# A change to a kernel

A Trainium2 kernel in raw Bass. Each change is traced through the code before it is run; then its result is given, and at the end why.

## The inputs

From the reference program:

~~~python
D_MODEL = 1024
BATCH = 1
SEQ = 256
DEPTH = 1
N_META = 16
EPS = 1e-6
BLOCK = 128
D_RNN = D_MODEL
RG_BLOCKS = 8
RG_BS = D_RNN // RG_BLOCKS
CONV_W = 4
RG_C = 8.0
MLA_HEADS = 16
Q_LORA = 384
KV_LORA = 256
QK_NOPE = 64
QK_ROPE = 32
V_DIM = 64
ROPE_BASE = 10000.0
PEER_HEADS = 8
PEER_NKEYS = 128
PEER_EXPERTS = PEER_NKEYS * PEER_NKEYS
PEER_QDIM = 256
PEER_TOPK = 16
IN_SIZES = (D_RNN, D_RNN, Q_LORA, KV_LORA, QK_ROPE, D_MODEL, D_MODEL)
IN_SPLITS = tuple(int(s) for s in np.cumsum(IN_SIZES)[:-1])
D_IN = int(sum(IN_SIZES))
DEPTH_2 = 2
N_A_LAYERS = DEPTH_2 // 2
N_B_LAYERS = DEPTH_2 - N_A_LAYERS
HEAD_DIM = 64
SB_HEADS = D_MODEL // HEAD_DIM
SWA_Q_HEADS = D_MODEL // HEAD_DIM
SWA_KV_HEADS = 4
SWA_GROUP = SWA_Q_HEADS // SWA_KV_HEADS
WINDOW = 128
Q_BLOCK = 128
D_FF = 2816
ROPE_THETA = 10000.0
RMS_EPS = 1e-6
FFN_RES_SCALE = 0.5
_drawn_inputs = setup_inputs
def setup_inputs(seed=0):
    out = dict(first_inputs(seed))
    for name, value in second_inputs(seed + 1).items():
        if name != "x":
            out[name + "_2"] = value
    return out
def setup_inputs(seed=0):
    import zlib
    import numpy as np
    out = dict(_drawn_inputs(seed))
    spreads = {}
    factors = {'norm1_g': 3.878,
     'rg_ba': 8.0,
     'rg_bx': 7.241,
     'q_norm_g': 7.607,
     'kv_norm_g': 7.747,
     'final_g': 4.714,
     'ffn1_norm_2': 4.788,
     'mix_norm_2': 3.901,
     'ffn2_norm_2': 5.967,
     'kv_norm_2': 8.0,
     'swa_sinks_2': 53.056,
     'final_norm_2': 8.289}
    for name, (base, spread) in spreads.items():
        noise = np.random.default_rng([zlib.crc32(name.encode()), seed]).standard_normal(out[name].shape)
        drawn = base * np.exp(spread * noise) if base else spread * noise
        out[name] = __import__('jax').numpy.asarray(drawn.astype(out[name].dtype))
    for name, factor in factors.items():
        out[name] = (out[name] * factor).astype(out[name].dtype)
    return out
~~~

## The kernel

This version passes the check below. Parts that the changes do not touch are left out, as marked.

~~~python
import numpy as np
import concourse.bass as bass
from concourse import mybir
from contextlib import ExitStack
F32 = mybir.dt.float32
F32R = mybir.dt.float32r
U32 = mybir.dt.uint32
ALU = mybir.AluOpType
ACT = mybir.ActivationFunctionType
AX = mybir.AxisListType
P = 128
D = 1024
C = D // P
S = 256
META = 16
T = S + META
# ... lines 17 to 20 left out
FF = 2816
NF = FF // P
FH = NF // 2
PH, NKEY, TOPK = 8, 128, 16
TAB = 1281
RAW = 4
# ... lines 27 to 31 left out
def ring_order():
# ... lines 33 to 41 left out
    first, width, pair, res, count, order, part, pairs_of = {}, {}, {}, {}, {}, [], {}, {}
    for name, blocks, cols, pairs in stages:
        first[name], width[name], pair[name], res[name], count[name] = b, cols, r, n, blocks
        order.append(name)
        part[name], pairs_of[name] = m, pairs
# ... lines 47 to 50 left out
    return first, width, pair, res, count, order, part, pairs_of
FIRST, WIDTH, PAIR, RES, BLOCKS, ORDER, PART, PAIRS_OF = ring_order()
END = FIRST[ORDER[-1]] + BLOCKS[ORDER[-1]]
NORMS = [("n1", C), ("cq", QL // P), ("ckv", KVL // P), ("n2", C), ("final1", 0), ("f0", C), ("mix0", C),
         ("f1", C), ("kv", C), ("f2", C), ("mix1", C), ("f3", C), ("final2", 0)]
# ... lines 56 to 61 stand in the diff
NV = sum(n for _, n in VECS)
class Chain:
    def __init__(self, eng, sem):
        self.eng, self.sem, self.n, self.off = eng, sem, 0, 0
    def link(self, ins):
        self.n += 1
        ins.then_inc(self.sem, 1)
        self.eng.wait_ge(self.sem, self.n + self.off)
    def loop(self, count, per, body):
        start = self.n
        with self.eng.Fori(0, count) as i:
            self.off = i * per
            body(i)
        self.off = 0
        assert self.n - start == per, (self.n - start, per)
        self.n = start + per * count
def program(nc, w, out, stop):
    ctx = ExitStack()
    with ctx:
        def sb(name, cols, dt=F32):
            return ctx.enter_context(nc.sbuf_tensor(name, [P, cols], dt))
        def sem(name):
            return ctx.enter_context(nc.semaphore(name))
# ... lines 85 to 87 left out
        xn_hi, xn_lo = sb("xn_hi", C * T, F32R), sb("xn_lo", C * T, F32R)
        op_hi, op_lo = sb("op_hi", 24 * S, F32R), sb("op_lo", 24 * S, F32R)
        h_all = sb("h_all", C * T)
        arena = sb("arena", 11520)
        half = sb("half", C * S)
        tmp = sb("tmp", 1088)
        acc = [sb(f"acc{i}", T) for i in range(2)]
# ... lines 95 to 98 left out
        vecs = sb("vecs", NV)
# ... lines 100 to 102 left out
        bank = [ctx.enter_context(nc.psum_tensor(f"bank{i}", [P, 512], F32)) for i in range(8)]
        def chunks(t, n, width, at=0):
            return t[:, at:at + n * width].rearrange("p (c t) -> p c t", t=width)
        h_t = chunks(h_all, C, T)
        hs = h_t[:, :, META:T]
        xf = [tmp[:, 0:T], tmp[:, T:2 * T]]
        sg = [tmp[:, 544:800], tmp[:, 800:1056]]
# ... lines 110 to 135 left out
        ones, ident, tri, swap = (tables[:, TAB + P * i:TAB + P * (i + 1)] for i in range(4))
        sb_mask, swa_mask = tables[:, 0:384], tables[:, 384:769]
        cos2, sin2 = tables[:, 769:769 + S], tables[:, 769 + S:TAB]
# ... lines 139 to 149 left out
        xq = (xn[0][:, :, 0:S], xn[1][:, :, 0:S])
        qk = chunks(arena, 2 * C, S)
        sv = chunks(arena, 2, D, 4096)
# ... lines 153 to 156 left out
        k_sh, v_sh, k_raw = chunks(arena, 2, S), chunks(arena, 2, S, 512), chunks(arena, 2, S, 1024)
        q_sw, q_half = chunks(arena, C, S, 2048), chunks(arena, C, S, 4096)
        sw_p = [arena[:, 6144 + 386 * n:6530 + 386 * n] for n in range(4)]
        sw_pt = [arena[:, 7688 + 384 * n:8072 + 384 * n] for n in range(2)]
        V_AT, at = {}, 0
# ... lines 162 to 164 left out
        def vec(name, c):
            return vecs[:, V_AT[name][0] + c:V_AT[name][0] + c + 1]
# ... lines 167 to 177 left out
        landed = [sem(f"landed{s}") for s in range(RAW)]
        hi_done, lo_done = sem("hi_done"), sem("lo_done")
        even_done, odd_done = sem("even_done"), sem("odd_done")
        act_read, dve_read = sem("act_read"), sem("dve_read")
        res_done = sem("res_done")
        part_done = sem("part_done")
        h_new = sem("h_new")
        ss_in, ss_done = sem("ss_in"), sem("ss_done")
        sd_done, rs_done = sem("sd_done"), sem("rs_done")
        xf_done, xhi_done, xlo_done = sem("xf_done"), sem("xhi_done"), sem("xlo_done")
# ... lines 188 to 200 left out
        dve_step, act_step = sem("dve_step"), sem("act_step")
        xt_ps, xt_read = sem("xt_ps"), sem("xt_read")
        q_done, q_read, key_done = sem("q_done"), sem("q_read"), sem("key_done")
        top_max, top_exp, expert_in = sem("top_max"), sem("top_exp"), sem("expert_in")
        gathered = [sem(f"gathered{s}") for s in range(4)]
# ... lines 206 to 212 stand in the diff
        tables2_in = sem("tables2_in")
        k_half, k_rot, q_swap, q_rot = sem("k_half"), sem("k_rot"), sem("q_swap"), sem("q_rot")
        sink_in = sem("sink_in")
# ... lines 216 to 230 stand in the diff
        def _(sp):
            sp.dma_start(h_t[:, :, :], w["x_t"]).then_inc(x_in, 16)
            sp.dma_start(tables[:, 0:960], w["tables1"]).then_inc(const_in, 16)
# ... lines 234 to 236 left out
            sp.dma_start(vecs[:, :], w["vecs"]).then_inc(const_in, 16)
            def load(name):
                src, cols = w[name], WIDTH[name]
                def body(k, i):
                    b = FIRST[name] + k
                    if b >= RAW:
                        sp.wait_ge(lo_done, b - RAW + 1 + 4 * i)
                    at = src[bass.ds(k + 4 * i, 1), :, :] if not isinstance(i, int) else src[k:k + 1, :, :]
                    sp.dma_start(raw[b % RAW][:, 0:cols], at.rearrange("a p n -> (a p) n"))\
                      .then_inc(landed[b % RAW], 16)
                each(sp, BLOCKS[name], body)
            for name in ORDER[:ORDER.index(stop) + 1]:
                load(name)
                if name == "pq":
                    sp.wait_ge(h_new, RES["out1"] + C)
                    sp.dma_start(tables[:, 0:TAB], w["tables2"]).then_inc(tables2_in, 16)
            sp.wait_ge(*((h_scaled, C) if stop == "pq" else (h_scaled, 2 * C) if stop == ORDER[-1] else (h_new, RES[stop] + C)))
            sp.dma_start(out, hs).then_inc(stored, 16)
            sp.wait_ge(stored, 16)
        @block.gpsimd
        def _(pool):
            pool.memset(eps[:, :], EPS).then_inc(pads, 1)
            pool.memset(xrp[:, :, 0:3], 0.0).then_inc(pads, 1)
            for part in ckvn:
                pool.memset(part[:, :, T:TP].bitcast(F32), 0.0).then_inc(pads, 1)
# ... lines 262 to 267 left out
            pool.wait_ge(ss_in, NORM["n2"] + 1)
# ... lines 269 to 279 left out
        def _(pe):
# ... lines 281 to 289 left out
            def even_free(r, i=0):
                if r >= 2:
                    pe.wait_ge(act_read, r - 1 + 4 * i)
            def odd_free(r, i=0):
                if r >= 2:
                    pe.wait_ge(dve_read, r - 1 + 4 * i)
            def pair_stage(name, x, n=T, norm=None, after=None):
                def body(k, i):
                    b, r = FIRST[name] + k, PAIR[name] + k
                    split_ready(name, k, i)
                    for c, free, done in ((0, even_free, even_done), (1, odd_free, odd_done)):
                        free(r, i)
# ... lines 302 to 307 stand in the diff
                    if after:
                        after(k)
# ... lines 310 to 318 stand in the diff
                    split_ready(name, k, i)
                    for c in range(2):
                        n = RES[name] + 2 * k + c
                        if n >= 2:
                            pe.wait_ge(h_new, n - 1 + 8 * i)
                        for kk in range(C):
                            if k == 0 and c == 0:
                                pe.wait_ge(*ready(kk))
                            last = mm3(bank[4 + n % 2][:, 0:S], tiles(b, C * c + kk), (x[0][:, kk, :], x[1][:, kk, :]),
                                       kk == 0, kk == C - 1)
                        last.then_inc(res_done, 1)
                each(pe, BLOCKS[name], body, per=2 * RAW)
# ... lines 331 to 334 left out
            for c in range(C):
# ... lines 336 to 339 left out
                mm3(bank[2 * (r % 2)][:, 0:T], tiles(FIRST["gates"], 2 * c), x).then_inc(even_done, 1)
                odd_free(r)
                mm3(bank[2 * (r % 2) + 1][:, 0:T], tiles(FIRST["gates"], 2 * c + 1), x).then_inc(odd_done, 1)
            pair_stage("lat", xn)
            pair_stage("gr", xs, n=S, after=lambda k: (norm_sum("cq", S), norm_sum("ckv", T)) if k == 1 else None)
            for k in range(4):
                split_ready("uq", k, 0)
                for c in range(4):
                    r = PAIR["uq"] + 2 * k + c // 2
                    (odd_free if c % 2 else even_free)(r)
                    for kk in range(3):
                        if k == 0 and c == 0:
                            pe.wait_ge(xlo_done, SPLIT0["cq"] + kk + 1)
# ... lines 353 to 445 left out
            def query_part(h, n):
                c, kk = n // C, n % C
# ... lines 448 to 473 left out
            for h in range(2):
                for n in range(2 * C):
                    if h == 0 and n < C:
                        pe.wait_ge(xlo_done, SPLIT0["n2"] + n + 1)
# ... lines 478 to 506 left out
            last.then_inc(y_back, 1)
            pe.wait_ge(peer_h, C)
            norm_sum("final1", S)
# ... lines 510 to 517 stand in the diff
                    c, part = k // 2, k % 2
                    n = RES[name] + c
                    split_ready(name, k, i)
                    if part == 0:
                        pe.wait_ge(h_new, n - 1 + 2 * i)
                    for t in range(FH):
                        kk = FH * part + t
                        if k < 2:
                            pe.wait_ge(in_lo, NF * f + kk + 1)
                        last = mm3(bank[4 + n % 2][:, 0:S], tiles(FIRST[name] + k, t),
                                   (inner[0][:, kk, :], inner[1][:, kk, :]), kk == 0, kk == NF - 1)
                    last.then_inc(res_done if part else part_done, 1)
                each(pe, BLOCKS[f"ffo{f}"], down, per=2 * RAW)
            def values_stage(name, blocks, width, per):
                parts = width // 512 or 1
                cols = min(width, 512)
                for k in range(blocks):
                    split_ready(name, k, 0)
                    b = FIRST[name] + k
                    for t in range(2):
                        for hf in range(parts):
# ... lines 539 to 541 left out
                            for kk in range(per):
                                ci = per * k + kk
                                at = width * kk + 512 * hf
                                last = mm3(bank[2 * (r % 2) + c][:, 0:cols],
                                           (xq[0][:, ci, P * t:P * t + P], xq[1][:, ci, P * t:P * t + P]),
                                           (w_hi[b % 2][:, at:at + cols], w_lo[b % 2][:, at:at + cols]),
                                           ci == 0, ci == C - 1)
                            if k == blocks - 1:
                                last.then_inc(odd_done if c else even_done, 1)
                    if k < blocks - 1:
                        last.then_inc(part_done, 1)
# ... lines 553 to 563 stand in the diff
                if h >= 4:
                    pe.wait_ge(z_mask, h - 3)
                rows_ = slice(base, base + 64)
                nc.tensor.matmul(four[h % 4][:, 0:S], qk[rows_, C + c, 0:P], qk[rows_, c, :], start=True, stop=True)
                nc.tensor.matmul(four[h % 4][:, S:S + P], qk[rows_, C + c, P:S], qk[rows_, c, P:S],
# ... lines 569 to 594 left out
            sb_values(H - 2)
            sb_values(H - 1)
            residual_stage("sbo", o2, lambda kk: (sbo_lo, kk + 1))
# ... lines 598 to 608 stand in the diff
                if k >= 2:
                    pe.wait_ge(q_rot, k - 1)
                for c in range(2):
                    last = nc.tensor.matmul(bank[4 + k % 2][:, S * c:S * c + S], swap, q_sw[:, 2 * k + c, :],
                                            start=True, stop=True)
                last.then_inc(q_swap, 1)
            pair_stage("sq", xq, n=S, norm="mix1", after=lambda k: swap_halves_of(k - 1) if k else None)
# ... lines 616 to 656 left out
        def _(act):
            chain = Chain(act, act_step)
            def round_block(b, cols, i=0):
                act.wait_ge(landed[b % RAW], 16 * (b // RAW + 1) + 16 * i)
                nc.scalar.activation(w_hi[b % 2][:, 0:cols], raw[b % RAW][:, 0:cols], ACT.Copy).then_inc(hi_done, 1)
            def done_of(name, k, i=0):
# ... lines 663 to 671 left out
                per = max(1, PAIRS_OF[name] // BLOCKS[name])
# ... lines 673 to 675 left out
            def round_next(name, k, i=0):
                b = FIRST[name] + k + 1
                if b >= END or (name == stop and k == BLOCKS[name] - 1 and isinstance(i, int)):
                    return
                nxt = name if k + 1 < BLOCKS[name] else ORDER[ORDER.index(name) + 1]
                if k >= 1 or not isinstance(i, int):
                    act.wait_ge(*done_of(name, k - 1, i))
                elif b >= 2:
                    prev = ORDER[ORDER.index(name) - 1]
                    act.wait_ge(*done_of(prev, BLOCKS[prev] - 1))
                round_block(b, WIDTH[nxt], i)
# ... lines 687 to 719 stand in the diff
                    copy(dst[0][:, c, 0:n], xf[c % 2][:, 0:n]).then_inc(xhi_done, 1)
            act.wait_ge(const_in, 80)
            act.wait_ge(pads, 1)
            lam = vecs[:, V_AT["lam"][0]:V_AT["lam"][0] + C]
            chain.link(nc.scalar.activation(lam_t[:, 0:C], lam, ACT.Abs))
            nc.scalar.activation(lam_t[:, 0:C], lam_t[:, 0:C], ACT.Exp, scale=-1.0).then_inc(lam_e, 1)
            round_block(0, TILE)
            norm_hi("n1", T, xn)
            def xr(k, i, ps):
                if k == 0:
                    act.wait_ge(pads, 2)
                copy(xrp[:, 2 * k, 3:3 + T], ps[:, 0:T]).then_inc(act_read, 1)
            def conv_parts(k):
                for c in (2 * k, 2 * k + 1):
                    act.wait_ge(conv_done, c + 1)
                    copy(conv[0][:, c, :], xc[:, c, :]).then_inc(conv_hi, 1)
# ... lines 736 to 739 left out
            for c in range(C):
                r = PAIR["gates"] + c
                act.wait_ge(even_done, r + 1)
                nc.scalar.activation(r_t[:, c, :], bank[2 * (r % 2)][:, 0:T], ACT.Sigmoid, bias=vec("ba", c))\
                  .then_inc(act_read, 1)
            act.wait_ge(dve_read, PAIR["lat"])
            nc.scalar.activation(i_t[:, :, :], i_t[:, :, :], ACT.Sigmoid).then_inc(lru_act, 1)
            def lat(k, i, ps):
                dst = (ckvf[:, 0, :], kr_raw, cqf[:, 1, :])[k]
                src = ps[:, 0:T] if k < 2 else ps[:, META:T]
                copy(dst, src).then_inc(act_read, 1)
# ... lines 751 to 864 left out
            def coefficient(n, s, i):
# ... lines 866 to 875 left out
                nc.scalar.activation(diag[s % 2], ident, ACT.Copy, scale=coef[:, 4 + s % 4:5 + s % 4]).then_inc(diag_done, 1)
            round_next("pq", 0)
            take_queries(0)
            for t in range(2):
                act.wait_ge(xt_ps, t + 1)
                copy(x_tok[:, t, 0:512], bank[4 + 2 * t][:, :]).then_inc(xt_read, 1)
# ... lines 882 to 884 left out
            for n in range(2 * PH):
# ... lines 886 to 901 left out
                if n > 0:
                    chain.loop(2, 8, lambda i: [coefficient(n, 8 + s, i) for s in range(4)])
                if n % 2 and n // 2 + 2 < PH:
                    round_next("pq", n // 2 + 2)
            for t in range(2):
                act.wait_ge(row_used, 16 * (2 * PH - 1 + t))
                copy(y_tok[:, t, 0:512], bank[4 + 2 * t][:, :]).then_inc(y_tok_act, 1)
# ... lines 909 to 938 stand in the diff
                chain.link(nc.scalar.activation(a, a, ACT.Exp))
                nc.scalar.activation(a, a, ACT.Ln, bias=1.0).then_inc(soft_in, 1)
# ... lines 941 to 947 left out
            def sb_take(m, i):
                act.wait_ge(sbo_done, 2 * m + 2 + 4 * i)
                copy(part(op_hi, S * m, S, i, 2 * S), bank[m % 2][:, 0:S]).then_inc(sbo_hi, 1)
# ... lines 951 to 955 left out
            sb_turn(0, 0)
            chain.loop(3, 4, lambda i: sb_turn(1, i))
# ... lines 958 to 973 stand in the diff
                src = sinks[:, h:h + 1] if isinstance(i, int) else soft[:, bass.ds(25 + h + 4 * i, 1)]
                copy(four[h % 4][:, P:P + 1], src).then_inc(sink_in, 1)
# ... lines 976 to 984 left out
            def sw_copy(h, i):
# ... lines 986 to 988 left out
                copy(sw_pt[h % 2], bank[6 + h % 2][:, 0:384]).then_inc(w_pt, 1)
                if h >= 2 and h % 2 == 0:
                    sw_take(h // 2 - 1, i)
            def sw_take(m, i):
                act.wait_ge(w_pv, 2 * m + 2 + 4 * i)
                copy(part(op_hi, S * m, S, i, 2 * S), bank[m % 2][:, 0:S]).then_inc(w_hi_o, 1)
# ... lines 995 to 1006 left out
            for h in range(H - 4, H):
                sw_exps(h, 0)
                if h + 2 < H:
                    sink(h + 2, 0)
# ... lines 1011 to 1018 stand in the diff
            v = nc.vector
            chain = Chain(dve, dve_step)
            link = chain.link
            def part(t, at, n, i=0, step=0):
                return t[:, at:at + n] if isinstance(i, int) else t[:, bass.ds(at + step * i, n)]
            def rest_of_block(b, cols, i=0):
                dve.wait_ge(hi_done, b + 1 + 4 * i)
                v.tensor_tensor(w_lo[b % 2][:, 0:cols], raw[b % RAW][:, 0:cols], w_hi[b % 2][:, 0:cols].bitcast(F32),
                                ALU.subtract).then_inc(lo_done, 1)
            def rest_next(name, k, i=0):
                b = FIRST[name] + k + 1
                if b >= END or (name == stop and k == BLOCKS[name] - 1 and isinstance(i, int)):
# ... lines 1031 to 1045 stand in the diff
                if c == 0:
                    ins = v.tensor_tensor(a, src, src, ALU.mult)
                else:
                    link(v.tensor_tensor(xf[0][:, 0:n], src, src, ALU.mult))
                    ins = v.tensor_tensor(a, a, xf[0][:, 0:n], ALU.add)
                if c == count - 1:
# ... lines 1052 to 1066 stand in the diff
                    v.tensor_tensor(dst[1][:, c, 0:n], whole(c), dst[0][:, c, 0:n].bitcast(F32), ALU.subtract)\
                     .then_inc(xlo_done, 1)
                for c in range(count):
# ... lines 1070 to 1077 stand in the diff
            def residual_stage(name, norm, scale=1.0):
# ... lines 1079 to 1108 stand in the diff
            link(v.tensor_scalar(z2, e, 2.0, None, ALU.add))
            link(v.reciprocal(z2, z2))
            link(v.tensor_tensor(z, z2, e, ALU.mult))
# ... lines 1112 to 1125 left out
            def xr(k, i, ps):
                v.tensor_copy(xrp[:, 2 * k + 1, 3:3 + T], ps[:, 0:T]).then_inc(dve_read, 1)
            def convolve(k):
                dve.wait_ge(act_read, PAIR["xr"] + k + 1)
                dve.wait_ge(dve_read, PAIR["xr"] + k + 1)
                dve.wait_ge(pads, 2)
                for c in (2 * k, 2 * k + 1):
                    y = xc[:, c, :]
                    link(v.tensor_scalar(y, xrp[:, c, 0:T], vec("cw0", c), vec("cb", c), ALU.mult, ALU.add))
                    for t in (1, 2, 3):
                        ins = v.scalar_tensor_tensor(y, xrp[:, c, t:t + T], vec(f"cw{t}", c), y, ALU.mult, ALU.add)
                        ins.then_inc(conv_done, 1) if t == 3 else link(ins)
# ... lines 1138 to 1161 left out
            def recurrence(k):
# ... lines 1163 to 1173 left out
                if k == 1:
                    dve.wait_ge(lru_act, 4)
                    link(v.tensor_tensor(i_t[:, :, :], i_t[:, :, :], r_t[:, :, :], ALU.mult))
                    for c in range(C):
                        ins = v.tensor_tensor_scan(xc[:, c, :], a_t[:, c, :], i_t[:, c, :], 0.0, ALU.mult, ALU.add)
# ... lines 1179 to 1192 left out
            for g in range(H // 8):
                ins = v.tensor_copy(kh[64:96, 8 * g:8 * g + 8, :],
# ... lines 1195 to 1352 left out
            def dot(n, s, i):
                q = 16 * n + s
                i4 = 0 if isinstance(i, int) else 4 * i
                turns = q // 4 + 1
# ... lines 1357 to 1385 left out
            for t in range(2):
                dve.wait_ge(row_used, 16 * (2 * PH - 1 + t))
                v.tensor_copy(y_tok[:, t, 512:D], bank[5 + 2 * t][:, :]).then_inc(y_tok_dve, 1)
# ... lines 1389 to 1391 left out
            for c in range(C):
                hc = hs[:, c, :]
                v.tensor_tensor(hc, hc, bank[c // 2][:, S * (c % 2):S * (c % 2) + S], ALU.add).then_inc(peer_h, 1)
                dve.wait_ge(peer_h, c + 1)
                link(v.tensor_tensor(xf[0][:, 0:S], hc, hc, ALU.mult))
                ins = v.tensor_tensor(a, a, xf[0][:, 0:S], ALU.add)
                ins.then_inc(ss_in, 1) if c == C - 1 else link(ins)
            def norm_in_place(name):
                j = NORM[name]
                a = acc[j % 2][:, 0:S]
                dve.wait_ge(sd_done, j + 1)
                v.reciprocal(a, a).then_inc(rs_done, 1)
                dve.wait_ge(rs_done, j + 1)
                for c in range(C):
                    v.scalar_tensor_tensor(hs[:, c, :], hs[:, c, :], vec(name, c), a, ALU.mult, ALU.mult).then_inc(h_scaled, 1)
# ... lines 1407 to 1442 stand in the diff
                dve.wait_ge(z_done, h + 1 + 4 * i)
                if h >= 4:
                    dve.wait_ge(w_done, h - 3 + 4 * i)
                link(v.scalar_tensor_tensor(zm[u], four[u][:, 0:384], SCALE, sb_mask, ALU.mult, ALU.add))
# ... lines 1447 to 1449 left out
            def exponents(h, i):
                u = h % 4
                dve.wait_ge(suf_done, h + 1 + 4 * i)
                v.tensor_tensor(zm[u], zm[u], bank[6 + u % 2][:, 0:384], ALU.subtract).then_inc(arg_done, 1)
            def softplus(h, i):
# ... lines 1455 to 1458 left out
                v.scalar_tensor_tensor(sp_t[u % 2], zm[u], 0.0, az[u % 2], ALU.max, ALU.add).then_inc(sp_done, 1)
            def sb_rest(m, i):
                dve.wait_ge(sbo_hi, m + 1 + 2 * i)
                v.tensor_tensor(part(op_lo, S * m, S, i, 2 * S), bank[m % 2][:, 0:S],
                                part(op_hi, S * m, S, i, 2 * S).bitcast(F32), ALU.subtract).then_inc(sbo_lo, 1)
# ... lines 1464 to 1478 left out
            sb_rest(H // 2 - 2, 0)
            sb_rest(H // 2 - 1, 0)
            residual_stage("sbo", "f1")
# ... lines 1482 to 1493 stand in the diff
                dve.wait_ge(k_half, 4)
                both = lambda x: x.unsqueeze(1).to_broadcast([P, 2, S])
                link(v.tensor_tensor(k_sh[:, :, :], k_sh[:, :, :], both(sin2), ALU.mult))
                link(v.tensor_tensor(k_raw[:, :, :], k_raw[:, :, :], both(cos2), ALU.mult))
# ... lines 1498 to 1505 stand in the diff
                swapped = bank[4 + k % 2].rearrange("p (c t) -> p c t", t=S)
                link(v.tensor_tensor(t, swapped, both(sin2), ALU.mult))
                link(v.tensor_tensor(q, q, both(cos2), ALU.mult))
                v.tensor_tensor(q, q, t, ALU.add).then_inc(q_rot, 1)
            def sq_in(k, i, ps):
# ... lines 1511 to 1517 stand in the diff
                s_ = four[u][:, 0:385]
                dve.wait_ge(sink_in, h + 1 + 4 * i)
                link(v.scalar_tensor_tensor(s_, s_, SCALE, swa_mask, ALU.mult, ALU.add))
# ... lines 1521 to 1532 left out
            def sw_rest(m, i):
                dve.wait_ge(w_hi_o, m + 1 + 2 * i)
                v.tensor_tensor(part(op_lo, S * m, S, i, 2 * S), bank[m % 2][:, 0:S],
                                part(op_hi, S * m, S, i, 2 * S).bitcast(F32), ALU.subtract).then_inc(w_lo_o, 1)
# ... lines 1537 to 1564 left out
def arrange(a):
# ... lines 1566 to 1589 left out
    for n in range(4):
        layer, which = n // 2, n % 2 + 1
        gate, up = np.split(a[f"ffn{which}_w_in_2"][layer], 2, axis=1)
# ... lines 1593 to 1596 left out
    w["qk"] = tiles_of(np.concatenate([q, k], axis=1), 2)
    w["sbv"] = v2.reshape(4, 2, P, D).transpose(0, 2, 1, 3).reshape(4, P, TILE)
    w["sbo"] = tiles_of(a["sb_w_o_2"][0], 2)
    kk, kv = np.split(a["kv_w_2"], 2, axis=1)
    w["kvk"] = tiles_of(kk, 2)
    w["kvv"] = rows_of(kv)[None]
    w["sq"] = tiles_of(a["swa_w_q_2"][0].reshape(D, H, 64)[:, HEAD_AT].reshape(D, D), 2)
    w["swo"] = tiles_of(a["swa_w_o_2"][0].reshape(H, 64, D)[HEAD_AT].reshape(D, D), 2)
# ... lines 1605 to 1620 left out
    before = np.where(p < p.T, f(0), no)
# ... lines 1622 to 1637 left out
~~~

## The check

Each version is built for the chip and then run in the instruction-level simulator with its race detector on. The run must end, and the outputs must be finite and agree with the reference within bounds. A version can fail by a data race, a semaphore race, a deadlock, NaN or inf, wrong values, a read of memory that it has not written, or a refusal by the build. The simulator fills memory that was never written with NaN and refuses most reads of bytes that still belong to an earlier tile. The race detector takes semaphore waits and drains, with what follows from them, as order. Queue order serves between TensorE's matmuls and transposes, except in the row-tile case below; on another engine it does not order a compute instruction's write after an earlier compute instruction's read, whatever the distance. It also counts as data races, when nothing orders them, two engines on one PSUM bank and 32-partition quadrant, reads included; two matmuls from different row tiles of one tiling mode into one bank and quadrant; and two Pool instructions in which different Q7 cores both read or both write the same 16 partitions, the cores being counted from each operand's start partition. A wait on an engine's compute instruction covers its earlier compute instructions. Most reads of SBUF or PSUM bytes last written under another tensor's name are refused, padding included.

## Change 1, to the kernel above

~~~diff
--- before.py
+++ after.py
@@ -56,6 +56,7 @@
 NORM = {name: j for j, name in enumerate([name for name, _ in NORMS if name != "f2"])}
 NORM["f2"] = NORM["kv"]
 SPLIT0 = {name: sum(c for _, c in NORMS[:j]) for j, (name, _) in enumerate(NORMS)}
+AFTER = ("f0", "mix0", "f1", "kv", "f2", "mix1", "f3")
 VECS = [("n1", C), ("cq", 3), ("ckv", 2), ("cw0", C), ("cw1", C), ("cw2", C), ("cw3", C), ("cb", C), ("ba", C),
         ("bx", C), ("lam", C), ("n2", C), ("final1", C), ("f0", C), ("f1", C), ("f2", C), ("f3", C), ("mix0", C),
         ("mix1", C), ("kv", C), ("final2", C)]
@@ -206,7 +207,9 @@
         dot_done, diag_done, row_used = sem("dot_done"), sem("diag_done"), sem("row_used")
         y_tok_act, y_tok_dve, y_back = sem("y_tok_act"), sem("y_tok_dve"), sem("y_back")
         peer_h, h_scaled = sem("peer_h"), sem("h_scaled")
+        gate_in, up_in = sem("gate_in"), sem("up_in")
         in_hi, in_lo = sem("in_hi"), sem("in_lo")
+        qk_scaled = sem("qk_scaled")
         z_done, z_mask, soft_in, sp_done = sem("z_done"), sem("z_mask"), sem("soft_in"), sem("sp_done")
         suf_done, arg_done, w_done, sbo_done = sem("suf_done"), sem("arg_done"), sem("w_done"), sem("sbo_done")
         sbo_hi, sbo_lo = sem("sbo_hi"), sem("sbo_lo")
@@ -216,15 +219,18 @@
         w_sc, w_mask, w_exp, w_p = sem("w_sc"), sem("w_mask"), sem("w_exp"), sem("w_p")
         w_tr, w_pt, w_pv, w_hi_o, w_lo_o = sem("w_tr"), sem("w_pt"), sem("w_pv"), sem("w_hi_o"), sem("w_lo_o")
         stored = sem("stored")
-        def each(eng, n, body, tail=0, per=RAW):
-            turns = (n - tail) // per
+        def each(eng, n, body, tail=0, per=RAW, peel=False):
+            first = RAW if peel else 0
+            for k in range(first):
+                body(k, 0)
+            turns = (n - tail - first) // per
             if turns >= 2:
                 with eng.Fori(0, turns) as i:
-                    for u in range(per):
+                    for u in range(first, first + per):
                         body(u, i * (per // RAW) if per > RAW else i)
             else:
                 turns = 0
-            for k in range(per * turns, n):
+            for k in range(first + per * turns, n):
                 body(k, 0)
         block = ctx.enter_context(nc.Block())
         @block.sync
@@ -302,6 +308,8 @@
                         o = bank[2 * (r % 2) + c][:, 0:n]
                         for kk in range(C):
                             if norm and k == 0 and c == 0:
+                                if norm in AFTER and norm != "f2" and kk == C - 1:
+                                    norm_sum(norm, S)
                                 pe.wait_ge(xlo_done, SPLIT0[norm] + kk + 1)
                             last = mm3(o, tiles(b, C * c + kk), (x[0][:, kk, :], x[1][:, kk, :]), kk == 0, kk == C - 1)
                         last.then_inc(done, 1)
@@ -310,9 +318,12 @@
                 each(pe, BLOCKS[name], body, per=2 * RAW)
             def norm_sum(name, n):
                 j = NORM[name]
+                a, o = acc[j % 2], bank[6 + j % 2]
                 pe.wait_ge(ss_in, j + 1)
-                nc.tensor.matmul(bank[6 + j % 2][:, 0:n], ones, acc[j % 2][:, 0:n], start=True, stop=True)\
-                  .then_inc(ss_done, 1)
+                if name in ("mix0", "kv"):
+                    for t in range(2):
+                        nc.tensor.matmul(o[:, S + t:S + t + 1], a[:, P * t:P * t + P], ones[:, 0:1], start=True, stop=True)
+                nc.tensor.matmul(o[:, 0:n], ones, a[:, 0:n], start=True, stop=True).then_inc(ss_done, 1)
             def residual_stage(name, x, ready):
                 def body(k, i):
                     b = FIRST[name] + k
@@ -510,8 +521,6 @@
             if stop == "pq":
                 return
             def swiglu(f, norm):
-                if norm != "f2":
-                    norm_sum(norm, S)
                 pair_stage(f"ffi{f}", xq, n=S, norm=norm)
                 def down(k, i):
                     name = f"ffo{f}"
@@ -553,11 +562,11 @@
             swiglu(0, "f0")
             if stop == "ffo0":
                 return
-            norm_sum("mix0", S)
             pair_stage("qk", xq, n=S, norm="mix0")
             values_stage("sbv", 4, D, 2)
             pe.wait_ge(act_read, PAIR["sbv"] + 2)
             pe.wait_ge(dve_read, PAIR["sbv"] + 2)
+            pe.wait_ge(qk_scaled, 8)
             pe.wait_ge(tables2_in, 16)
             def logits(h):
                 base, c = 64 * (h % 2), h // 2
@@ -598,11 +607,9 @@
             if stop == "sbo":
                 return
             swiglu(1, "f1")
-            norm_sum("kv", S)
             pair_stage("kvk", xq, n=S, norm="kv")
             values_stage("kvv", 1, S, C)
             swiglu(2, "f2")
-            norm_sum("mix1", S)
             def swap_halves_of(k):
                 pe.wait_ge(act_read, PAIR["sq"] + k + 1)
                 pe.wait_ge(dve_read, PAIR["sq"] + k + 1)
@@ -687,33 +694,49 @@
             def stage_start(name):
                 prev = ORDER[ORDER.index(name) - 1]
                 act.wait_ge(*done_of(prev, BLOCKS[prev] - 1))
-            def pair_stage(name, body, start=True, tail=0, before=None, after=None):
+            def pair_stage(name, body, start=True, tail=0, before=None, after=None, norm=None):
                 if start:
                     stage_start(name)
                 def step(k, i):
                     round_next(name, k, i)
                     if before:
                         before(k)
+                    if norm and k == 0:
+                        norm_root(norm)
                     r = PAIR[name] + k
                     act.wait_ge(even_done, r + 1 + 4 * i)
                     body(k, i, bank[2 * (r % 2)])
                     if after:
                         after(k)
-                each(act, BLOCKS[name], step, tail)
-            def residual_stage(name):
+                each(act, BLOCKS[name], step, tail, peel=norm is not None)
+            def residual_stage(name, norm=None):
                 stage_start(name)
-                each(act, BLOCKS[name], lambda k, i: round_next(name, k, i), 1)
+                halves = name.startswith("ffo")
+                def hi(m, i=0):
+                    act.wait_ge(xf_done, SPLIT0[norm] + m + 1 + 2 * i)
+                    copy(part(xn_hi, T * m, S, i, 2 * T), sg[m % 2]).then_inc(xhi_done, 1)
+                def step(k, i):
+                    round_next(name, k, i)
+                    if norm and k >= 1 and not (halves and k % 2):
+                        for m in (k // 2 - 1,) if halves else (2 * k - 2, 2 * k - 1):
+                            hi(m, i)
+                each(act, BLOCKS[name], step, 1, peel=norm is not None)
+                if norm:
+                    for m in (C - 1,) if halves else (C - 2, C - 1):
+                        hi(m)
             def copy(o, x):
                 return nc.scalar.activation(o, x, ACT.Copy)
-            def norm_root(name, n, size):
+            def norm_root(name, n=S, size=D):
                 j = NORM[name]
+                if name in ("mix0", "kv"):
+                    n = S + 2
                 act.wait_ge(ss_done, j + 1)
                 nc.scalar.activation(acc[j % 2][:, 0:n], bank[6 + j % 2][:, 0:n], ACT.Sqrt, bias=eps[:, :],
                                      scale=1.0 / size).then_inc(sd_done, 1)
             def part(t, at, n, i=0, step=0):
                 return t[:, at:at + n] if isinstance(i, int) else t[:, bass.ds(at + step * i, n)]
             def norm_hi(name, n, dst, size=D):
-                if name != "f2":
+                if name not in AFTER:
                     norm_root(name, n, size)
                 for c in range(dict(NORMS)[name]):
                     act.wait_ge(xf_done, SPLIT0[name] + c + 1)
@@ -909,30 +932,35 @@
             norm_root("final1", S, D)
             if stop == "pq":
                 return
-            def swiglu(f, norm, first=False):
-                norm_hi(norm, S, xq)
+            def swiglu(f, norm, following):
                 def up(k, i, ps):
                     r = PAIR[f"ffi{f}"] + k
                     act.wait_ge(dve_read, r - 1 + 4 * i)
-                    nc.scalar.activation(sg[k % 2], ps[:, 0:S], ACT.Silu).then_inc(act_read, 1)
+                    act.wait_ge(gate_in, NF * f + k + 1 + 4 * i)
+                    nc.scalar.activation(sg[k % 2], xf[k % 2][:, 0:S], ACT.Silu).then_inc(act_read, 1)
                     act.wait_ge(dve_read, r + 1 + 4 * i)
                     copy(part(op_hi, S * k, S, i, 4 * S), xf[k % 2][:, 0:S]).then_inc(in_hi, 1)
-                pair_stage(f"ffi{f}", up)
-                residual_stage(f"ffo{f}")
-            swiglu(0, "f0")
+                if norm == "f2":
+                    norm_hi(norm, S, xq)
+                pair_stage(f"ffi{f}", up, norm=norm if norm != "f2" else None)
+                residual_stage(f"ffo{f}", following)
+            norm_hi("f0", S, xq)
+            swiglu(0, "f0", "mix0")
             if stop == "ffo0":
                 return
-            norm_hi("mix0", S, xq)
             def qk_in(k, i, ps):
                 copy(part(arena, 2 * S * k, S, i, 8 * S), ps[:, 0:S]).then_inc(act_read, 1)
-            pair_stage("qk", qk_in)
+            pair_stage("qk", qk_in, norm="mix0")
             stage_start("sbv")
             for k in range(4):
                 round_next("sbv", k)
+            def over_rms(norm, o, ps, t):
+                act.wait_ge(rs_done, NORM[norm] + 1)
+                return nc.scalar.activation(o, ps, ACT.Copy, scale=acc[NORM[norm] % 2][:, S + t:S + t + 1])
             for t in range(2):
                 r = PAIR["sbv"] + t
                 act.wait_ge(even_done, r + 1)
-                copy(sv[:, t, 0:512], bank[2 * (r % 2)][:, :]).then_inc(act_read, 1)
+                over_rms("mix0", sv[:, t, 0:512], bank[2 * (r % 2)][:, :], t).then_inc(act_read, 1)
             def softplus(h, i):
                 a = az[h % 2]
                 act.wait_ge(z_mask, h + 1 + 4 * i)
@@ -958,16 +986,14 @@
             weights(H - 2, 0)
             weights(H - 1, 0)
             sb_take(H // 2 - 1, 0)
-            residual_stage("sbo")
+            residual_stage("sbo", "f1")
             if stop == "sbo":
                 return
-            swiglu(1, "f1")
-            norm_hi("kv", S, xq)
-            pair_stage("kvk", lambda k, i, ps: copy(k_raw[:, 0, :], ps[:, 0:S]).then_inc(act_read, 1))
-            pair_stage("kvv", lambda k, i, ps: copy(v_sh[:, 0, :], ps[:, 0:S]).then_inc(act_read, 1))
-            swiglu(2, "f2")
-            norm_hi("mix1", S, xq)
-            pair_stage("sq", lambda k, i, ps: copy(q_sw[:, 2 * k, :], ps[:, 0:S]).then_inc(act_read, 1))
+            swiglu(1, "f1", "kv")
+            pair_stage("kvk", lambda k, i, ps: copy(k_raw[:, 0, :], ps[:, 0:S]).then_inc(act_read, 1), norm="kv")
+            pair_stage("kvv", lambda k, i, ps: over_rms("kv", v_sh[:, 0, :], ps[:, 0:S], 0).then_inc(act_read, 1))
+            swiglu(2, "f2", "mix1")
+            pair_stage("sq", lambda k, i, ps: copy(q_sw[:, 2 * k, :], ps[:, 0:S]).then_inc(act_read, 1), norm="mix1")
             act.wait_ge(k_rot, 2)
             def sink(h, i):
                 act.wait_ge(w_sc, h + 1 + 4 * i)
@@ -1011,8 +1037,8 @@
                 sw_copy(h - 1, 0)
             sw_copy(H - 1, 0)
             sw_take(H // 2 - 1, 0)
-            residual_stage("swo")
-            swiglu(3, "f3")
+            residual_stage("swo", "f3")
+            swiglu(3, "f3", None)
             norm_root("final2", S, D)
         @block.vector
         def _(dve):
@@ -1031,15 +1057,17 @@
                     return
                 nxt = name if k + 1 < BLOCKS[name] else ORDER[ORDER.index(name) + 1]
                 rest_of_block(b, WIDTH[nxt], i)
-            def pair_stage(name, body, tail=0, after=None):
+            def pair_stage(name, body, tail=0, after=None, norm=None):
                 def step(k, i):
                     rest_next(name, k, i)
+                    if norm and k == 0:
+                        inverse_rms(norm)
                     r = PAIR[name] + k
                     dve.wait_ge(odd_done, r + 1 + 4 * i)
                     body(k, i, bank[2 * (r % 2) + 1])
                     if after:
                         after(k)
-                each(dve, BLOCKS[name], step, tail)
+                each(dve, BLOCKS[name], step, tail, peel=norm is not None)
             def square_sum(name, src, n, c, count):
                 j = NORM[name]
                 a = acc[j % 2][:, 0:n]
@@ -1052,15 +1080,19 @@
                     ins.then_inc(ss_in, 1)
                 else:
                     link(ins)
+            def inverse_rms(name, n=S):
+                j = NORM[name]
+                a = acc[j % 2][:, 0:S + 2 if name in ("mix0", "kv") else n]
+                dve.wait_ge(sd_done, j + 1)
+                v.reciprocal(a, a).then_inc(rs_done, 1)
+                dve.wait_ge(rs_done, j + 1)
             def norm_apply(name, src, n, dst, full=None):
                 def whole(c):
                     return xf[c % 2][:, 0:n] if full is None else full[:, c, :]
                 j, s0 = NORM[name], SPLIT0[name]
                 a = acc[j % 2][:, 0:n]
-                if name != "f2":
-                    dve.wait_ge(sd_done, j + 1)
-                    v.reciprocal(a, a).then_inc(rs_done, 1)
-                    dve.wait_ge(rs_done, j + 1)
+                if name not in AFTER:
+                    inverse_rms(name, n)
                 count = dict(NORMS)[name]
                 def rest(c):
                     dve.wait_ge(xhi_done, s0 + c + 1)
@@ -1070,8 +1102,11 @@
                     if c >= 2:
                         rest(c - 2)
                         dve.wait_ge(xlo_done, s0 + c - 1)
-                    v.scalar_tensor_tensor(whole(c), src[:, c, :], vec(name, c), a, ALU.mult, ALU.mult)\
-                     .then_inc(xf_done, 1)
+                    if name in AFTER:
+                        ins = v.tensor_scalar(whole(c), src[:, c, :], vec(name, c), None, ALU.mult)
+                    else:
+                        ins = v.scalar_tensor_tensor(whole(c), src[:, c, :], vec(name, c), a, ALU.mult, ALU.mult)
+                    ins.then_inc(xf_done, 1)
                 for c in range(max(0, count - 2), count):
                     rest(c)
                 dve.wait_ge(xlo_done, s0 + count)
@@ -1079,30 +1114,44 @@
                 j = NORM[norm]
                 a = acc[j % 2][:, 0:S]
                 link(v.memset(a, 0.0))
-                blocks = BLOCKS[name] // C if BLOCKS[name] > C else 1
-                per = 1 if blocks == 2 else 2
+                halves = name.startswith("ffo")
+                after = norm in AFTER
+                def chunk(m, i):
+                    n = RES[name] + m
+                    dve.wait_ge(res_done, n + 1 + 2 * i)
+                    hc = h_t[:, m, META:T] if isinstance(i, int) else h_all[:, bass.ds(T * m + META + 2 * T * i, S)]
+                    v.scalar_tensor_tensor(hc, bank[4 + n % 2][:, 0:S], scale, hc, ALU.mult, ALU.add).then_inc(h_new, 1)
+                    dve.wait_ge(h_new, n + 1 + 2 * i)
+                    if after:
+                        gain = vec(norm, m) if isinstance(i, int) else vecs[:, bass.ds(V_AT[norm][0] + m + 2 * i, 1)]
+                        v.tensor_scalar(sg[m % 2], hc, gain, None, ALU.mult).then_inc(xf_done, 1)
+                    link(v.tensor_tensor(xf[0][:, 0:S], hc, hc, ALU.mult))
+                    ins = v.tensor_tensor(a, a, xf[0][:, 0:S], ALU.add)
+                    if m == C - 1 and isinstance(i, int):
+                        ins.then_inc(ss_in, 1)
+                    else:
+                        link(ins)
+                def lo(m, i=0):
+                    dve.wait_ge(xhi_done, SPLIT0[norm] + m + 1 + 2 * i)
+                    v.tensor_tensor(part(xn_lo, T * m, S, i, 2 * T), sg[m % 2],
+                                    part(xn_hi, T * m, S, i, 2 * T).bitcast(F32), ALU.subtract).then_inc(xlo_done, 1)
+                    dve.wait_ge(xlo_done, SPLIT0[norm] + m + 1 + 2 * i)
                 def step(k, i):
                     rest_next(name, k, i)
-                    if blocks == 2 and k % 2 == 0:
-                        return
-                    for c in range(per):
-                        m = per * k + c if blocks == 1 else k // 2
-                        n = RES[name] + m
-                        dve.wait_ge(res_done, n + 1 + 2 * i)
-                        hc = h_t[:, m, META:T] if isinstance(i, int) else h_all[:, bass.ds(T * m + META + 2 * T * i, S)]
-                        v.scalar_tensor_tensor(hc, bank[4 + n % 2][:, 0:S], scale, hc, ALU.mult, ALU.add).then_inc(h_new, 1)
-                        dve.wait_ge(h_new, n + 1 + 2 * i)
-                        link(v.tensor_tensor(xf[0][:, 0:S], hc, hc, ALU.mult))
-                        ins = v.tensor_tensor(a, a, xf[0][:, 0:S], ALU.add)
-                        if m == C - 1 and isinstance(i, int):
-                            ins.then_inc(ss_in, 1)
-                        else:
-                            link(ins)
-                turns = 0 if blocks == 1 else (BLOCKS[name] - 1) // RAW
-                if turns:
-                    chain.loop(turns, 4, lambda i: [step(k, i) for k in range(RAW)])
-                for k in range(RAW * turns, BLOCKS[name]):
+                    if after and k >= 1 and not (halves and k % 2):
+                        for m in (k // 2 - 1,) if halves else (2 * k - 2, 2 * k - 1):
+                            lo(m, i)
+                    for m in () if halves and k % 2 == 0 else (k // 2,) if halves else (2 * k, 2 * k + 1):
+                        chunk(m, i)
+                if halves:
+                    for k in range(RAW):
+                        step(k, 0)
+                    chain.loop(2, 4, lambda i: [step(RAW + k, i) for k in range(RAW)])
+                for k in range(3 * RAW if halves else 0, BLOCKS[name]):
                     step(k, 0)
+                if after:
+                    for m in (C - 1,) if halves else (C - 2, C - 1):
+                        lo(m)
             dve.wait_ge(const_in, 80)
             dve.wait_ge(lam_e, 1)
             e, z, z2, q, lam = (lam_t[:, C * n:C * n + C] for n in (0, 2, 3, 4, 5))
@@ -1407,36 +1456,53 @@
             norm_in_place("final1")
             if stop == "pq":
                 return
+            dve.wait_ge(h_scaled, C)
+            norm_apply("f0", hs, S, xq)
             for c in range(C):
-                dve.wait_ge(h_scaled, c + 1)
                 square_sum("f0", hs[:, c, :], S, c, C)
             def swiglu(f, norm, following, between=None):
-                norm_apply(norm, hs, S, xq)
-                if between:
+                rms, u = acc[NORM[norm] % 2][:, 0:S], acc[(NORM[norm] + 1) % 2][:, 0:S]
+                if norm == "f2":
+                    norm_apply(norm, hs, S, xq)
                     between()
                 def up(k, i, ps):
                     r, n = PAIR[f"ffi{f}"] + k, NF * f + k
+                    dve.wait_ge(even_done, r + 1 + 4 * i)
+                    v.tensor_tensor(xf[k % 2][:, 0:S], bank[2 * (r % 2)][:, 0:S], rms, ALU.mult).then_inc(gate_in, 1)
+                    dve.wait_ge(odd_done, r + 1 + 4 * i)
+                    v.tensor_tensor(u, ps[:, 0:S], rms, ALU.mult).then_inc(up_in, 1)
+                    dve.wait_ge(up_in, n + 1 + 4 * i)
                     dve.wait_ge(act_read, r + 1 + 4 * i)
-                    v.tensor_tensor(xf[k % 2][:, 0:S], sg[k % 2], ps[:, 0:S], ALU.mult).then_inc(dve_read, 1)
+                    v.tensor_tensor(xf[k % 2][:, 0:S], sg[k % 2], u, ALU.mult).then_inc(dve_read, 1)
                     dve.wait_ge(in_hi, n + 1 + 4 * i)
                     v.tensor_tensor(part(op_lo, S * k, S, i, 4 * S), xf[k % 2][:, 0:S],
                                     part(op_hi, S * k, S, i, 4 * S).bitcast(F32), ALU.subtract).then_inc(in_lo, 1)
                     dve.wait_ge(in_lo, n + 1 + 4 * i)
-                pair_stage(f"ffi{f}", up)
+                def step(k, i):
+                    rest_next(f"ffi{f}", k, i)
+                    if k == 0 and norm != "f2":
+                        inverse_rms(norm)
+                    up(k, i, bank[2 * ((PAIR[f"ffi{f}"] + k) % 2) + 1])
+                each(dve, NF, step, peel=True)
                 residual_stage(f"ffo{f}", following, 0.5)
             swiglu(0, "f0", "mix0")
             if stop == "ffo0":
                 return
-            norm_apply("mix0", hs, S, xq)
+            inverse = acc[NORM["mix0"] % 2]
             def qk_in(k, i, ps):
-                v.tensor_scalar(part(arena, 2 * S * k + S, S, i, 8 * S), ps[:, 0:S], 1.0, None, ALU.mult).then_inc(dve_read, 1)
-            pair_stage("qk", qk_in)
+                v.tensor_tensor(part(arena, 2 * S * k + S, S, i, 8 * S), ps[:, 0:S], inverse[:, 0:S], ALU.mult)\
+                 .then_inc(dve_read, 1)
+                dve.wait_ge(act_read, PAIR["qk"] + k + 1 + 4 * i)
+                q = part(arena, 2 * S * k, S, i, 8 * S)
+                v.tensor_tensor(q, q, inverse[:, 0:S], ALU.mult).then_inc(qk_scaled, 1)
+            pair_stage("qk", qk_in, norm="mix0")
             for k in range(4):
                 rest_next("sbv", k)
             for t in range(2):
                 r = PAIR["sbv"] + t
                 dve.wait_ge(odd_done, r + 1)
-                v.tensor_copy(sv[:, t, 512:D], bank[2 * (r % 2) + 1][:, :]).then_inc(dve_read, 1)
+                v.tensor_scalar(sv[:, t, 512:D], bank[2 * (r % 2) + 1][:, :], inverse[:, S + t:S + t + 1], None, ALU.mult)\
+                 .then_inc(dve_read, 1)
             dve.wait_ge(tables2_in, 16)
             def masked_logits(h, i):
                 u = h % 4
@@ -1482,12 +1548,15 @@
             if stop == "sbo":
                 return
             swiglu(1, "f1", "kv")
-            norm_apply("kv", hs, S, xq)
-            pair_stage("kvk", lambda k, i, ps: v.tensor_copy(k_raw[:, 1, :], ps[:, 0:S]).then_inc(dve_read, 1))
-            pair_stage("kvv", lambda k, i, ps: v.tensor_copy(v_sh[:, 1, :], ps[:, 0:S]).then_inc(dve_read, 1))
+            inverse_kv = acc[NORM["kv"] % 2]
+            pair_stage("kvk", lambda k, i, ps: v.tensor_copy(k_raw[:, 1, :], ps[:, 0:S]).then_inc(dve_read, 1), norm="kv")
+            pair_stage("kvv", lambda k, i, ps: v.tensor_scalar(v_sh[:, 1, :], ps[:, 0:S], inverse_kv[:, S + 1:S + 2], None,
+                                                               ALU.mult).then_inc(dve_read, 1))
             def rotate_keys():
                 dve.wait_ge(act_read, PAIR["kvk"] + 1)
                 dve.wait_ge(dve_read, PAIR["kvk"] + 1)
+                over = inverse_kv[:, 0:S].unsqueeze(1).to_broadcast([P, 2, S])
+                link(v.tensor_tensor(k_raw[:, :, :], k_raw[:, :, :], over, ALU.mult))
                 for base in (0, 64):
                     for dst, src in ((base, base + 32), (base + 32, base)):
                         v.tensor_copy(k_sh[dst:dst + 32, :, :], k_raw[src:src + 32, :, :]).then_inc(k_half, 1)
@@ -1498,8 +1567,11 @@
                 v.tensor_tensor(k_sh[:, :, :], k_sh[:, :, :], k_raw[:, :, :], ALU.add).then_inc(k_rot, 1)
                 v.tensor_scalar(sinks, small[:, TOPK:TOPK + H], 1.0 / SCALE, None, ALU.mult).then_inc(k_rot, 1)
             swiglu(2, "f2", "mix1", rotate_keys)
-            norm_apply("mix1", hs, S, xq)
+            inverse_mix1 = acc[NORM["mix1"] % 2][:, 0:S]
             def rotate_queries(k):
+                if k == 0:
+                    link(v.tensor_tensor(sin2, sin2, inverse_mix1, ALU.mult))
+                    link(v.tensor_tensor(cos2, cos2, inverse_mix1, ALU.mult))
                 dve.wait_ge(q_swap, k + 1)
                 q, t = q_sw[:, 2 * k:2 * k + 2, :], q_half[:, 2 * k:2 * k + 2, :]
                 both = lambda x: x.unsqueeze(1).to_broadcast([P, 2, S])
@@ -1511,7 +1583,7 @@
                 v.tensor_copy(q_sw[:, 2 * k + 1, :], ps[:, 0:S]).then_inc(dve_read, 1)
                 if k:
                     rotate_queries(k - 1)
-            pair_stage("sq", sq_in)
+            pair_stage("sq", sq_in, norm="mix1")
             rotate_queries(3)
             def sw_mask(h, i):
                 u = h % 4
~~~

### Trace

1. The hunks, in order.
 - `AFTER` names seven norms. New semaphores are `gate_in`, `up_in`, `qk_scaled`.
 - `each` gains `peel`, which runs `RAW` bodies before any Fori.
 - PE: `norm_sum` moves into the first block of a pair stage. For mix0 and kv it also writes columns S and S+1 of bank 6+j%2. Logits wait `qk_scaled`.
 - ACT: `pair_stage` and `residual_stage` take `norm` and peel. The high halves come from `sg`. `norm_root` covers S+2 columns for mix0 and kv. `swiglu` applies Silu to a scaled gate in `xf`. `over_rms` scales the values.
 - DVE: `inverse_rms` is split out, gains alone multiply h, and the residual step writes `sg` and `xn_lo`. `up` scales gate and up parts, with `u` in the other `acc`. qk, kvk, kvv and sq outputs get the inverse later.

2. Norm slots. `NORM` skips f2: f0=5, mix0=6, f1=7, kv=8 (f2 too), mix1=9, f3=10, final2=11. In swiglu(0), `rms` is acc[1] and `u` is acc[0]. The following mix0 sum clears acc[0] after `u` was read and `in_lo` waited. swiglu(2) has `rms` acc[0] and `u` acc[1], and mix1 then uses acc[1]. Does `u` overwrite a live inverse? No: mix0's inverse in acc[0] is last read by sbv, before swiglu(1).

3. The column sums. `a[:, P * t:P * t + P]` against `ones[:, 0:1]` gives, on partition m, the sum for token P·t+m. Each has start=True, and the later write touches columns 0:256 of the same bank. The Trainium skill's PSUM page says first_mm clears bits and not data, so columns 256 and 257 survive. `acc` is 272 wide, so 258 columns fit.

4. The residual stage with halves: `ffo` has 16 blocks (8 chunks, two halves each). DVE runs k=0..3, then `chain.loop(2, 4, ...)` on k=4..7 with i=0,1, then 12..15. Each turn has chunks m=2,3 with two links apiece, which is 4 and meets the assert. ACT: first=4, turns=(16-1-4)//4=2, the rest 12..15; hi at k=4 is m=1, at k=6 m=2, and C-1 at the end. Before `sg[m % 2]` is rewritten, `lo(m-2)` waited `xhi_done` and read it. At m=2 (k=5), lo(0) ran at k=2. Closed.

5. `sbo` and `swo` have 4 blocks: ACT peels all four, turns is negative and becomes 0, and range(4, 4) is empty. lo(0), lo(1) precede chunks 2, 3. Closed.

6. `ffi` has 22 blocks: first=4, turns=(22-4)//4=4, bodies 4..7 with i=0..3 reach 19, then 20 and 21. ACT waits `gate_in` NF·f+k+1+4i before reading `xf`. DVE waits `act_read` r+1 before multiplying. The even bank is read by DVE before `gate_in`, so PE's wait on `act_read` covers that read. `u` is covered by `up_in`. Closed.

7. `qk` has 8 blocks: peel 4, turns=1, under 2, so 4..7 run straight. `qk_scaled` reaches 8, and the DVE rescale of the even part waits `act_read` PAIR+k+1. Both q and k are scaled. `sq` has 4 blocks, all peeled. `rotate_queries(0)` runs at k=1, after `inverse_rms`. cos2 and sin2 occupy 769..1280, and swa_mask ends at 769, so no later mask is changed.

8. `kvk`. How many blocks? `w["kvk"] = tiles_of(kk, 2)`, and kk is 1024 by 256 (4 KV heads of 64), so two column chunks and one block. The passing code agrees: `k_raw[:, 0, :]` on ACT and `k_raw[:, 1, :]` on DVE carry no k, and `rotate_keys` waits `PAIR["kvk"] + 1`. The new calls pass `norm="kv"`, so both engines call `each(..., BLOCKS[name], step, tail, peel=norm is not None)` with n=1. In `each`, `first = RAW if peel else 0` is 4, and `for k in range(first): body(k, 0)` has no bound by n. So step(0), step(1), step(2) and step(3) all run. Then turns = (1-0-4)//4 = -1, reset to 0, and range(4, 1) is empty. Three surplus steps per engine.

9. Does any line stop the surplus steps? `round_next` returns only at b >= END or at the stopping block, and this has no effect on the step's `even_done` wait. Let R = PAIR["kvk"]. PE's own `kvk` stage does not peel and issues one pair.
 - step(0): even_done R+1 arrives from kvk.
 - step(1): even_done R+2 arrives from kvv, since PE's `values_stage` gives one pair. ACT copies the kvv product into `k_raw[:, 0, :]`, DVE likewise into `k_raw[:, 1, :]`: wrong data.
 - step(2): ACT waits `even_done` R+3 and DVE waits `odd_done` R+3, which are ffi2's first pair.

10. Can PE give ffi2's first pair? Its body has norm "f2", so it waits `xlo_done >= SPLIT0["f2"] + 1` before the first product. That increment comes from `norm_apply("f2", ...)` on DVE, fed by ACT's `norm_hi("f2", ...)`. Both stand inside swiglu(2), after the kvk and kvv calls. `xlo_done` is at SPLIT0["kv"]+8 = SPLIT0["f2"], one short. So ACT and DVE wait for PE while PE waits for DVE. SP and Pool raise none of these semaphores.

11. Might an earlier stop be met? `done_of` is partly left out, but a stall there, for kvk k=1 at step(2), would also be a wait in the same cycle. For weight buffers, rounding at step(1) waits the kvk block done, and `rest_of_block` follows `hi_done`. No unordered access appears in the printed lines before the cycle.

12. Weighing: the arithmetic of the delayed inverse is consistent, and the race suspicions close. The unbounded peel on a one-block stage is certain on every schedule. The corrupted k_raw never reaches an output, because the run cannot get past ffi2's first pair. The forecast is a deadlock, with ACT and DVE in surplus kvk steps and PE waiting `xlo_done` for f2.

Verdict before the run: it deadlocks (chance of passing: 3 in 100).

### Result

The version failed with a data race.

~~~text
RaceCondition: Single-core race (core 0)
READ(acc0) without proper synchronization with prior op WRITE(acc0) which is Activation instruction #1122, but this READ is only synchronized with Activation instructions through #1119.
Prior Instruction I-14371 : ACT Activation wait:S[ss_done]>=7 out=[dt.float32@acc0_set:[[272, 128], [1, 258]]] in=[dt.float32@bank6_set:[[512, 128], [1, 258]], dt.float32@eps_set:[[1, 128], [1, 1]], 0.0009765625, 0] func=ActivationFunctionType.Sqrt  update:S[sd_done]++1
Current Instruction I-18588 : DVE TensorTensor wait:S[dve_step]>=662 out=[dt.float32@acc0_set:[[272, 128], [1, 256]]] in=[dt.float32@acc0_set:[[272, 128], [1, 256]], dt.float32@tmp_set:[[1088, 128], [1, 256]]] op=AluOpType.add  update:S[ss_in]++1
~~~

## Trying a fix

ACT #1122 is mix0's Sqrt (wait ss_done>=7, j=6); the DVE add raising ss_in closes mix0's sum in acc0, and is ordered only with ACT through #1119. `norm_sum` now sits under `k == 0` in PE's pair body. `ffi0` has 22 blocks and PE uses per=8, so `each` makes two Fori turns and emits body 0 inside them. f0's sum runs twice, and ss_done reaches 7 before mix0's sum is complete. ffi1 and ffi3 repeat the slip. A repair must take block 0 out of the loop on PE: peeling, as ACT and DVE do, also keeps the sum's new place. Step 8's separate fault, four peeled bodies for one-block `kvk`, still lies behind, and PE would now share it, so the peel is bounded by n.

~~~diff
--- before.py
+++ after.py
@@ -221,5 +221,5 @@
         stored = sem("stored")
         def each(eng, n, body, tail=0, per=RAW, peel=False):
-            first = RAW if peel else 0
+            first = min(RAW, n) if peel else 0
             for k in range(first):
                 body(k, 0)
@@ -316,5 +316,5 @@
                     if after:
                         after(k)
-                each(pe, BLOCKS[name], body, per=2 * RAW)
+                each(pe, BLOCKS[name], body, per=2 * RAW, peel=norm in AFTER)
             def norm_sum(name, n):
                 j = NORM[name]
~~~

PE's ffi stages run blocks 0 to 3 straight, two turns over 4 to 19, then 20 and 21, so each norm raises ss_done once and mix0's Sqrt waits for its own sum. Buffer and bank parities hold, since each turn covers eight blocks. `kvk` runs one body per engine. The risks are the left-out `split_ready` under the shifted loop, and faults in later stages that the first race hid; the printed waits there appear to close. Chance of passing: 77 in 100.

The patched version passed the check.

The run confirms the patched version under the check; it was not run on a chip. The patch cures the fault, adds no wait and gives up nothing of the change. Neither hunk was run alone, so the `kvk` fault that the `min(RAW, n)` bound removes was seen in no run. The forecast's "each norm raises ss_done once" is loose by one name: f2 has no sum of its own and shares kv's. "A repair must take block 0 out of the loop on PE" is too strict: by the printed code it is enough to take the sum out of the loop, for instance back to its old place ahead of `pair_stage` (not run).

## Why change 1 failed

Where every increment is 1, as on `ss_done` here, a wait for a count is safe only if each increment that it does not count is ordered after the wait or after the increments that it counts. Here the second increment of f0's sum comes before mix0's own, and nothing orders it after the wait of mix0's Sqrt. It comes from the printed `each`, which hands the same u to the body on every turn. Before the change, `swiglu` called `norm_sum` on PE once, ahead of `pair_stage` and outside any loop. A chip would be exposed too: the Trainium skill's architecture page says engines synchronise only through semaphores, and Sqrt could also read bank6 before the sum (not run).

The trace in hindsight. Step 6 went wrong: "`ffi` has 22 blocks: first=4, turns=(22-4)//4=4" ran only the loop of ACT and DVE. The PE loop, 22 // 8 = 2 turns with u from 0 to 7, was never run. Step 3 checked what `norm_sum` writes but not how many times it is issued. Step 9 even noted that PE does not peel, but looked only at `kvk`.

Step 11's "No unordered access appears in the printed lines before the cycle" and step 12's closing of the race suspicions are therefore false: this race comes at mix0, before `kvk`. The unbounded peel of steps 8 to 10 is a real second fault by the printed code, not seen in a run, since the race ended the first one. The patched version lacks it: `first = min(RAW, n)` gives 1 for `kvk`.

To carry over. When a once-only semaphore increment moves into a loop body under a test such as `k == 0`, run that engine's own loop and count the increments: an unroll index that restarts each turn repeats it, and a later fixed wait can then be met early.
